# A change to a kernel

A Trainium2 kernel in raw Bass for eight cores. Each change is traced through the code before it is run; then its result is given, and at the end why.

## The inputs

From the reference program:

~~~python
D_MODEL = 2048
BATCH = 4
SEQ = 4096
DEPTH = 1
MLA_HEADS = 8
QK_NOPE_DIM = 128
QK_ROPE_DIM = 64
V_HEAD_DIM = 128
Q_LORA_RANK = 512
KV_LORA_RANK = 256
ROPE_THETA = 10000.0
Q_BLOCK = 128
DIL_PATTERNS = ((128, 1), (512, 4), (2048, 16))
DIL_GROUPS = 3
DIL_HEADS_PER_GROUP = 4
DIL_HEADS = DIL_GROUPS * DIL_HEADS_PER_GROUP
DIL_HEAD_DIM = 128
DIL_BLOCK = 128
ALIBI_MAX_BIAS = 8.0
D_FF = 5504
CONV_WIDTH = 3
NORM_EPS = 1e-6
MLA_Q_DIM = MLA_HEADS * (QK_NOPE_DIM + QK_ROPE_DIM)
MLA_KV_DIM = MLA_HEADS * (QK_NOPE_DIM + V_HEAD_DIM)
DIL_QKV_DIM = DIL_HEADS * DIL_HEAD_DIM
DIL_OUT_DIM = DIL_HEADS_PER_GROUP * DIL_HEAD_DIM
IN_SPLITS = (Q_LORA_RANK, KV_LORA_RANK, QK_ROPE_DIM, DIL_QKV_DIM, DIL_QKV_DIM, DIL_QKV_DIM, D_MODEL, D_MODEL)
D_IN = Q_LORA_RANK + KV_LORA_RANK + QK_ROPE_DIM + 3 * DIL_QKV_DIM + 2 * D_MODEL
kernel_name = 'hybrid_mla_dilated_convffn'
def setup_inputs(seed: int = 0) -> dict:
    key = jax.random.key(seed)
    ks = jax.random.split(key, 17)
    def w(k, shape, fan_in):
        return jax.random.normal(k, shape, jnp.float32) * (fan_in ** -0.5)
    def gain(k, shape):
        return 1.0 + 0.02 * jax.random.normal(k, shape, jnp.float32)
    return {
        'x': jax.random.normal(ks[0], (BATCH, SEQ, D_MODEL), jnp.float32),
        'attn_norm_g': gain(ks[1], (DEPTH, D_MODEL)),
        'w_in': w(ks[2], (DEPTH, D_MODEL, D_IN), D_MODEL),
        'b_gate': 0.02 * jax.random.normal(ks[3], (DEPTH, 2 * D_MODEL), jnp.float32),
        'q_norm_g': gain(ks[4], (DEPTH, Q_LORA_RANK)),
        'w_uq': w(ks[5], (DEPTH, Q_LORA_RANK, MLA_Q_DIM), Q_LORA_RANK),
        'kv_norm_g': gain(ks[6], (DEPTH, KV_LORA_RANK)),
        'w_ukv': w(ks[7], (DEPTH, KV_LORA_RANK, MLA_KV_DIM), KV_LORA_RANK),
        'w_o_mla': w(ks[8], (DEPTH, MLA_HEADS * V_HEAD_DIM, D_MODEL), MLA_HEADS * V_HEAD_DIM),
        'w_o_dil': w(ks[9], (DEPTH, DIL_OUT_DIM, D_MODEL), DIL_OUT_DIM),
        'w_out': w(ks[10], (DEPTH, D_MODEL, D_MODEL), D_MODEL),
        'ffn_norm_g': gain(ks[11], (DEPTH, D_MODEL)),
        'w_up': w(ks[12], (DEPTH, D_MODEL, 2 * D_FF), D_MODEL),
        'conv_w': w(ks[13], (DEPTH, CONV_WIDTH, 2 * D_FF), CONV_WIDTH),
        'conv_b': 0.02 * jax.random.normal(ks[14], (DEPTH, 2 * D_FF), jnp.float32),
        'w_down': w(ks[15], (DEPTH, D_FF, D_MODEL), D_FF),
        'final_norm_g': gain(ks[16], (D_MODEL,)),
    }
~~~

## The kernel

This version passes the check below. Parts that the changes do not touch are left out, as marked.

~~~python
import numpy as np
from contextlib import ExitStack
import concourse.bass as bass
import concourse.mybir as mybir
from concourse.bass_utils import run_bass_kernel_spmd
F32, BF16 = mybir.dt.float32, mybir.dt.bfloat16
AF = mybir.ActivationFunctionType
ALU = mybir.AluOpType
D = 2048
SEQ = 4096
NOWN = 2048
HALO0 = 2046
NEXT = NOWN + 2
D_FF = 5504
EPS = 1e-6
NEG = -30000.0
SC_MLA = 192.0 ** -0.5
SC_DIL = 128.0 ** -0.5
DILS = (1, 4, 16)
V_ATTN_G, V_FFN_G, V_FIN_G, V_Q_G, V_KV_G, V_BGATE, V_CONVB, V_CONVW, V_CTX, V_EPS, V_TINY, NVEC = \
    0, 16, 32, 48, 52, 54, 86, 172, 430, 431, 432, 433
DBG = {}
class T:
    __slots__ = ("name", "t", "lw", "rd")
    def __init__(self, name, t):
        self.name, self.t, self.lw, self.rd = name, t, None, []
class View:
    def __init__(self, parent, ap):
        self.p, self.t = parent, ap
    lw = property(lambda s: s.p.lw, lambda s, v: setattr(s.p, "lw", v))
    rd = property(lambda s: s.p.rd, lambda s, v: setattr(s.p, "rd", v))
class Op:
    __slots__ = ("eng", "fn", "reads", "writes", "dma", "key", "deps", "need_inc", "sem", "val",
                 "idx", "phase", "xdeps", "par")
    def __init__(self, eng, fn, reads, writes, dma, key, xdeps=None):
        self.eng, self.fn, self.reads, self.writes, self.dma, self.key = eng, fn, reads, writes, dma, key
        self.deps, self.need_inc, self.sem, self.val, self.xdeps = [], False, None, 0, xdeps or []
        self.par = False
class Prog:
    ENGS = ("pe", "act", "dve", "pool", "sp")
    def __init__(self, nc, es):
        self.nc, self.es = nc, es
        self.eobj = {"pe": nc.tensor, "act": nc.scalar, "dve": nc.vector, "pool": nc.gpsimd, "sp": nc.sync}
        self.esem = {e: es.enter_context(nc.semaphore("sem_" + e)) for e in self.ENGS}
        self.ecnt = {e: 0 for e in self.ENGS}
        self.ksem, self.kcnt = {}, {}
        self.waited = {e: {} for e in self.ENGS}
        self.ops, self.nops, self.phase = [], 0, 0
        self.last = {e: None for e in self.ENGS}
        self.pending_dma = []
        self.stores = []
        self.stats = {e: 0 for e in self.ENGS}
    def op(self, eng, fn, reads=(), writes=(), dma=False, key=None, xdeps=None):
        o = Op(eng, fn, list(reads), list(writes), dma, key, xdeps)
        o.idx, o.phase = self.nops, self.phase
        self.nops += 1
        self.ops.append(o)
        return o
    def dma(self, eng, out_ap, in_ap, reads=(), writes=(), key=None, par=False, **kw):
        assert key is not None
        o = self.op(eng, lambda E: E.dma_start(out=out_ap, in_=in_ap, **kw), reads, writes, True, key)
        o.par = par
        return o
    def _sem_for_key(self, key):
        if key not in self.ksem:
            self.ksem[key] = self.es.enter_context(self.nc.semaphore("k_" + key))
            self.kcnt[key] = 0
        return self.ksem[key]
    def end_phase(self):
# ... lines 70 to 115 left out
        for o in ops + bars:
            E = self.eobj[o.eng]
# ... lines 118 to 145 left out
class Ring:
    def __init__(self, tiles):
        self.tiles, self.i = tiles, 0
    def next(self):
        t = self.tiles[self.i % len(self.tiles)]
        self.i += 1
        return t
def build_program(stop_after=99, dbg=False):
    nc = bass.Bass("TRN2", target_bir_lowering=False)
    es = ExitStack()
    P = Prog(nc, es)
    def dram(name, shape, dt, kind):
        return nc.dram_tensor(name, list(shape), dt, kind=kind).ap()
    xT = dram("xT", [16, 128, 16, 256], F32, "ExternalInput")
    vecs_d = dram("vecs", [128, NVEC], F32, "ExternalInput")
    cos_d = dram("cosT", [64, SEQ], F32, "ExternalInput")
    sin_d = dram("sinT", [64, SEQ], F32, "ExternalInput")
    tri_d = dram("tri", [128, 128], F32, "ExternalInput")
    bm_d = dram("biasmat", [128, 12 * 2 * 128], F32, "ExternalInput")
    ident_d = dram("ident", [128, 128], F32, "ExternalInput")
    w_lat_d = dram("w_lat", [7, 128, 16 * 128], F32, "ExternalInput")
    w_dil_d = dram("w_dil", [36, 128, 16 * 128], F32, "ExternalInput")
    w_gate_d = dram("w_gate", [32, 128, 16 * 128], F32, "ExternalInput")
    w_uq_d = dram("w_uq", [16, 128, 4 * 128], F32, "ExternalInput")
    w_ukv_d = dram("w_ukv", [16, 128, 2 * 128], F32, "ExternalInput")
    w_omla_d = dram("w_omla", [16, 128, 8 * 128], F32, "ExternalInput")
    w_odil_d = dram("w_odil", [16, 128, 4 * 128], F32, "ExternalInput")
    w_out_d = dram("w_out", [16, 128, 16 * 128], F32, "ExternalInput")
    w_up_d = dram("w_up", [86, 128, 16 * 128], F32, "ExternalInput")
    w_dn0_d = dram("w_dn0", [16, 128, 22 * 128], F32, "ExternalInput")
    w_dn1_d = dram("w_dn1", [16, 128, 21 * 128], F32, "ExternalInput")
    outT = dram("outT", [4, 128, 16, 512], F32, "ExternalOutput")
    Hs = dram("Hs", [16, 128, 16, 256], BF16, "Internal")
    MOs = dram("MOs", [12, 128, NEXT], BF16, "Internal")
    Hs_T = T("Hs", None)
    MOs_T = T("MOs", None)
    def sb(ctx, name, shape, dt):
        return T(name, ctx.enter_context(nc.sbuf_tensor(name, list(shape), dt)))
    banks = [T("bank%d" % i, es.enter_context(nc.psum_tensor("bank%d" % i, [128, 512], F32))) for i in range(7)]
    tbank_t = es.enter_context(nc.psum_tensor("tbank", [128, 1024], BF16))
    tbank = T("tbank", tbank_t)
    tps = Ring([View(tbank, tbank_t[:, i * 128:(i + 1) * 128]) for i in range(8)])
    vecs = sb(es, "vecs_sb", [128, NVEC], F32)
    ones = sb(es, "ones_sb", [128, 128], BF16)
    tri = sb(es, "tri_sb", [128, 128], BF16)
    ident = sb(es, "ident_sb", [128, 128], BF16)
    P.dma("sp", vecs.t[:], vecs_d, writes=[vecs], key="c_vecs")
    P.dma("pool", tri.t[:], tri_d, writes=[tri], key="c_tri")
    P.dma("pool", ident.t[:], ident_d, writes=[ident], key="c_ident")
    P.op("dve", lambda E: E.memset(ones.t[:], 1.0), writes=[ones])
    ones32 = sb(es, "ones32_sb", [128, 128], F32)
    P.op("dve", lambda E: E.memset(ones32.t[:], 1.0), writes=[ones32])
    def dump(name, tile, shape2):
        d = dram("dbg_" + name, shape2, F32, "ExternalOutput")
        src = tile.t[:]
        if len(src.shape) == 3:
            d = d.rearrange("p (a b) -> p a b", a=src.shape[1])
        elif len(src.shape) == 4:
            d = d.rearrange("p (a b c) -> p a b c", a=src.shape[1], b=src.shape[2])
        P.dma("pool", d, src, reads=[tile], key="dbg_" + name)
    def sl(start, count, step):
        return slice(start, start + (count - 1) * step + 1, step)
    def vcol(c, n=128):
        return vecs.t[0:n, c:c + 1]
    def mm(out_T, out_ap, lhsT_ap, rhs_ap, start, stop, reads):
        P.op("pe", lambda E: E.matmul(out_ap, lhsT=lhsT_ap, rhs=rhs_ap, start=start, stop=stop),
             reads=reads, writes=[out_T])
    def act(out_T, out_ap, in_ap, func, reads, bias=None, scale=None):
        kw = {}
        if bias is not None:
            kw["bias"] = bias
        if scale is not None:
            kw["scale"] = scale
        P.op("act", lambda E: E.activation(out=out_ap, in_=in_ap, func=func, **kw), reads=reads, writes=[out_T])
    def tt(out_T, out_ap, in0, in1, op, reads, eng="dve"):
        P.op(eng, lambda E: E.tensor_tensor(out=out_ap, in0=in0, in1=in1, op=op), reads=reads, writes=[out_T])
    def stt(out_T, out_ap, in0, scalar, in1, op0, op1, reads):
        P.op("dve", lambda E: E.scalar_tensor_tensor(out=out_ap, in0=in0, scalar=scalar, in1=in1, op0=op0, op1=op1),
             reads=reads, writes=[out_T])
    def ts(out_T, out_ap, in0, s1, s2, op0, op1, reads):
        if s2 is None:
            P.op("dve", lambda E: E.tensor_scalar(out=out_ap, in0=in0, scalar1=s1, scalar2=None, op0=op0),
                 reads=reads, writes=[out_T])
        else:
            P.op("dve", lambda E: E.tensor_scalar(out=out_ap, in0=in0, scalar1=s1, scalar2=s2, op0=op0, op1=op1),
                 reads=reads, writes=[out_T])
    def recip(out_T, ap, reads):
        P.op("dve", lambda E: E.reciprocal(out=ap, in_=ap), reads=reads, writes=[out_T])
    def rstd_from_ss(ss_T, n, rs_T, inv_dim):
        act(rs_T, rs_T.t[:, 0:n], ss_T.t[:, 0:n], AF.Ln, [ss_T, vecs], bias=vcol(V_EPS), scale=inv_dim)
        act(rs_T, rs_T.t[:, 0:n], rs_T.t[:, 0:n], AF.Exp, [rs_T], scale=-0.5)
    TW = 256
    lat = ExitStack()
    cqn = sb(lat, "cqn", [128, 4, NEXT], BF16)
    ckvn = sb(lat, "ckvn", [128, 2, SEQ], BF16)
    kpe = sb(lat, "kpe", [64, SEQ], BF16)
    with ExitStack() as ph:
        wl = [sb(ph, "wl%d" % i, [128, 16, 128], BF16) for i in range(7)]
        for i in range(7):
            P.dma("pool", wl[i].t[:], w_lat_d[i].rearrange("p (k m) -> p k m", m=128), writes=[wl[i]], key="wl%d" % i)
        xr = Ring([sb(ph, "x1_%d" % i, [128, 16, TW], F32) for i in range(3)])
        sqr = Ring([sb(ph, "sq1_%d" % i, [128, 16, TW], BF16) for i in range(2)])
        hr = Ring([sb(ph, "h1_%d" % i, [128, 16, TW], BF16) for i in range(4)])
        rsr = Ring([sb(ph, "rs1_%d" % i, [128, TW], F32) for i in range(5)])
        raw = Ring([sb(ph, "raw1_%d" % i, [128, 4, TW], F32) for i in range(2)])
        sqs = Ring([sb(ph, "sqs1_%d" % i, [128, 4, TW], BF16) for i in range(2)])
        csr = Ring([sb(ph, "cs1_%d" % i, [64, 2, TW], F32) for i in range(4)])
        tmr = Ring([sb(ph, "tm1_%d" % i, [64, 2, TW], F32) for i in range(2)])
        pb = Ring(banks[0:5])
        ssb = Ring(banks[5:7])
        def stage_n(j):
            t0 = j * TW
            jt, jo = t0 // 512, t0 % 512
            xt = xr.next()
            P.dma("sp", xt.t[:], xT[j], writes=[xt], key="x1_%d" % (j % 3))
            cs = csr.next()
            P.dma("sp", cs.t[:, 0, :], cos_d[:, t0:t0 + TW], writes=[cs], key="cs1a_%d" % (j % 4))
            P.dma("sp", cs.t[:, 1, :], sin_d[:, t0:t0 + TW], writes=[cs], key="cs1b_%d" % (j % 4))
            sq = sqr.next()
            act(sq, sq.t[:], xt.t[:], AF.Square, [xt])
            ss = ssb.next()
            for kc in range(16):
                mm(ss, ss.t[:, 0:TW], ones.t[:], sq.t[:, kc, :], kc == 0, kc == 15, [ones, sq])
            rs = rsr.next()
            rstd_from_ss(ss, TW, rs, 1.0 / D)
            ht = hr.next()
            for kc in range(16):
                stt(ht, ht.t[:, kc, :], xt.t[:, kc, :], vcol(V_ATTN_G + kc), rs.t[:, 0:TW], ALU.mult, ALU.mult, [xt, rs, vecs])
            P.dma("pool", Hs[j], ht.t[:], reads=[ht], key="h1_%d" % (j % 4))
            return ht, cs
        def stage_l(j, ht, cs):
            t0 = j * TW
            def latent(chunks, gcol, nfeat, dst, dst_col, c0, n):
                rw, sqq = raw.next(), sqs.next()
                for ci, ch in enumerate(chunks):
                    b = pb.next()
                    for kc in range(16):
                        mm(b, b.t[:, 0:n], wl[ch].t[:, kc, :], ht.t[:, kc, c0:c0 + n], kc == 0, kc == 15, [wl[ch], ht])
                    act(rw, rw.t[:, ci, 0:n], b.t[:, 0:n], AF.Copy, [b])
                    act(sqq, sqq.t[:, ci, 0:n], b.t[:, 0:n], AF.Square, [b])
                s2 = ssb.next()
                for ci in range(len(chunks)):
                    mm(s2, s2.t[:, 0:n], ones.t[:], sqq.t[:, ci, 0:n], ci == 0, ci == len(chunks) - 1, [ones, sqq])
                r2 = rsr.next()
                rstd_from_ss(s2, n, r2, 1.0 / nfeat)
                for ci in range(len(chunks)):
                    stt(dst, dst.t[:, ci, dst_col:dst_col + n], rw.t[:, ci, 0:n], vcol(gcol + ci), r2.t[:, 0:n],
                        ALU.mult, ALU.mult, [rw, r2, vecs])
            if t0 + TW > HALO0:
                c0 = max(HALO0 - t0, 0)
                latent([0, 1, 2, 3], V_Q_G, 512, cqn, t0 + c0 - HALO0, c0, TW - c0)
            latent([4, 5], V_KV_G, 256, ckvn, t0, 0, TW)
            ba, bb = pb.next(), pb.next()
            for kc in range(16):
                mm(ba, ba.t[0:64, 0:TW], wl[6].t[:, kc, 0:64], ht.t[:, kc, :], kc == 0, kc == 15, [wl[6], ht])
            for kc in range(16):
                mm(bb, bb.t[0:64, 0:TW], wl[6].t[:, kc, 64:128], ht.t[:, kc, :], kc == 0, kc == 15, [wl[6], ht])
            tm = tmr.next()
            tt(tm, tm.t[:, 0, :], ba.t[0:64, 0:TW], cs.t[:, 0, :], ALU.mult, [ba, cs])
            tt(tm, tm.t[:, 1, :], bb.t[0:64, 0:TW], cs.t[:, 1, :], ALU.mult, [bb, cs])
            tt(kpe, kpe.t[:, t0:t0 + TW], tm.t[:, 0, :], tm.t[:, 1, :], ALU.add, [tm])
        NT1 = SEQ // TW
        LOOK1 = 2
        staged = [stage_n(j) for j in range(LOOK1)]
        for j in range(NT1):
            if j + LOOK1 < NT1:
                staged.append(stage_n(j + LOOK1))
            stage_l(j, *staged.pop(0))
        if dbg and stop_after == 1:
            dump("cqn", cqn, [128, 4 * NEXT])
            dump("ckvn", ckvn, [128, 2 * SEQ])
            dump("kpe", kpe, [64, SEQ])
        P.end_phase()
    if stop_after == 1:
        return nc, es, P
    QG = [(HALO0, 2)] + [(NOWN + 512 * i, 512) for i in range(4)]
    with ExitStack() as ph:
# ... lines 323 to 325 left out
        P.dma("pool", wuq_all.t[:], w_uq_d.rearrange("o p (k m) -> p o k m", m=128), writes=[wuq_all], key="wuq")
        wuq = [View(wuq_all, wuq_all.t[:, i]) for i in range(16)]
        wukv = [View(wukv_all, wukv_all.t[:, i]) for i in range(16)]
        cosq = sb(ph, "cosq", [64, NEXT], F32)
        sinq = sb(ph, "sinq", [64, NEXT], F32)
        P.dma("sp", cosq.t[:], cos_d[:, HALO0:SEQ], writes=[cosq], key="cosq")
        P.dma("sp", sinq.t[:], sin_d[:, HALO0:SEQ], writes=[sinq], key="sinq")
        khr = Ring([sb(ph, "kh%d" % i, [128, SEQ], BF16) for i in range(2)])
        vhr = Ring([sb(ph, "vh%d" % i, [128, SEQ], BF16) for i in range(2)])
        qnr = Ring([sb(ph, "qn%d" % i, [128, NEXT], BF16) for i in range(2)])
        qpr = Ring([sb(ph, "qp%d" % i, [64, NEXT], BF16) for i in range(2)])
        ptr = Ring([sb(ph, "pt%d" % i, [128, 512], BF16) for i in range(8)])
        tmr = Ring([sb(ph, "tm2_%d" % i, [64, 2, 512], F32) for i in range(2)])
        rzr = Ring([sb(ph, "rz%d" % i, [128, 512], F32) for i in range(2)])
        osr = Ring([sb(ph, "os%d" % i, [128, 512], BF16) for i in range(2)])
        pb = Ring(banks[0:3])
        ob = Ring([(banks[3], banks[4]), (banks[5], banks[6])])
        pend, LOOK = [], 6
        for h in range(8):
            wk, wv, wqn, wqp = wukv[2 * h], wukv[2 * h + 1], wuq[2 * h], wuq[2 * h + 1]
            Kh, Vh, qn, qp = khr.next(), vhr.next(), qnr.next(), qpr.next()
            for tg in range(8):
                b = pb.next()
                for kc in range(2):
                    mm(b, b.t[:, :], wk.t[:, kc, :], ckvn.t[:, kc, tg * 512:(tg + 1) * 512], kc == 0, kc == 1, [wk, ckvn])
                act(Kh, Kh.t[:, tg * 512:(tg + 1) * 512], b.t[:, :], AF.Copy, [b])
            for tg in range(8):
                b = pb.next()
                for i in range(4):
                    tb = tg * 4 + i
                    for kc in range(2):
                        mm(b, b.t[:, i * 128:(i + 1) * 128], ckvn.t[:, kc, tb * 128:(tb + 1) * 128], wv.t[:, kc, :],
                           kc == 0, kc == 1, [wv, ckvn])
                act(Vh, Vh.t[:, tg * 512:(tg + 1) * 512], b.t[:, :], AF.Copy, [b])
            for (q0, n) in QG:
                c0 = q0 - HALO0
                b = pb.next()
                for kc in range(4):
                    mm(b, b.t[:, 0:n], wqn.t[:, kc, :], cqn.t[:, kc, c0:c0 + n], kc == 0, kc == 3, [wqn, cqn])
                act(qn, qn.t[:, c0:c0 + n], b.t[:, 0:n], AF.Copy, [b])
                ba, bb = pb.next(), pb.next()
                for kc in range(4):
                    mm(ba, ba.t[0:64, 0:n], wqp.t[:, kc, 0:64], cqn.t[:, kc, c0:c0 + n], kc == 0, kc == 3, [wqp, cqn])
                for kc in range(4):
                    mm(bb, bb.t[0:64, 0:n], wqp.t[:, kc, 64:128], cqn.t[:, kc, c0:c0 + n], kc == 0, kc == 3, [wqp, cqn])
                tm = tmr.next()
                tt(tm, tm.t[:, 0, 0:n], ba.t[0:64, 0:n], cosq.t[:, c0:c0 + n], ALU.mult, [ba, cosq])
                tt(tm, tm.t[:, 1, 0:n], bb.t[0:64, 0:n], sinq.t[:, c0:c0 + n], ALU.mult, [bb, sinq])
                tt(qp, qp.t[:, c0:c0 + n], tm.t[:, 0, 0:n], tm.t[:, 1, 0:n], ALU.add, [tm])
            for (q0, n) in QG:
                kb_last = (q0 + n - 1) // 128
                Ob, Zb = ob.next()
                for kb in range(kb_last + 1):
                    k0 = kb * 128
                    qlo = max(q0, k0)
                    nn = q0 + n - qlo
                    cl = qlo - HALO0
                    S = pb.next()
                    mm(S, S.t[:, 0:nn], Kh.t[:, k0:k0 + 128], qn.t[:, cl:cl + nn], True, False, [Kh, qn])
                    mm(S, S.t[:, 0:nn], kpe.t[0:64, k0:k0 + 128], qp.t[0:64, cl:cl + nn], False, True, [kpe, qp])
                    Pt = ptr.next()
                    act(Pt, Pt.t[:, 0:nn], S.t[:, 0:nn], AF.Exp, [S, vecs],
                        bias=(vcol(V_CTX) if k0 < NOWN else None), scale=SC_MLA)
                    if qlo < k0 + 128:
                        m = min(q0 + n, k0 + 128) - qlo
                        off = qlo - k0
                        tt(Pt, Pt.t[:, 0:m], Pt.t[:, 0:m], tri.t[:, off:off + m], ALU.mult, [Pt, tri])
                    def stage_b(Ob=Ob, Zb=Zb, Vh=Vh, Pt=Pt, k0=k0, qlo=qlo, q0=q0, n=n, nn=nn, kb=kb, kb_last=kb_last, h=h):
                        mm(Ob, Ob.t[:, qlo - q0:n], Vh.t[:, k0:k0 + 128], Pt.t[:, 0:nn], kb == 0, kb == kb_last, [Vh, Pt])
                        mm(Zb, Zb.t[:, qlo - q0:n], ones.t[:], Pt.t[:, 0:nn], kb == 0, kb == kb_last, [ones, Pt])
                        if kb == kb_last:
                            rz, osb = rzr.next(), osr.next()
                            act(rz, rz.t[:, 0:n], Zb.t[:, 0:n], AF.Ln, [Zb, vecs], bias=vcol(V_TINY))
                            act(rz, rz.t[:, 0:n], rz.t[:, 0:n], AF.Exp, [rz], scale=-1.0)
                            tt(osb, osb.t[:, 0:n], Ob.t[:, 0:n], rz.t[:, 0:n], ALU.mult, [Ob, rz])
                            P.dma("sp", MOs[h][:, q0 - HALO0:q0 - HALO0 + n], osb.t[:, 0:n], reads=[osb],
                                  key="os%d" % ((osr.i - 1) % 2))
                    pend.append(stage_b)
                    while len(pend) > LOOK:
                        pend.pop(0)()
        while pend:
            pend.pop(0)()
        P.end_phase()
    if stop_after == 2:
        with ExitStack() as ph:
            mo_dbg = sb(ph, "mo_dbg", [128, 12, NEXT], BF16)
            P.dma("sp", mo_dbg.t[:], MOs.rearrange("c p t -> p c t"), writes=[mo_dbg], key="modbg")
            dump("mo", mo_dbg, [128, 12 * NEXT])
            P.end_phase()
        return nc, es, P
    lat.close()
    with ExitStack() as ph:
        bm = sb(ph, "bm", [128, 12, 256], F32)
        hr = Ring([sb(ph, "h3_%d" % i, [128, 2, 16, 256], BF16) for i in range(2)])
        wr = Ring([sb(ph, "w3_%d" % i, [128, 16, 128], BF16) for i in range(12)])
        qT = [sb(ph, "dq%d" % g, [128, 2560], BF16) for g in range(3)]
        KBASE = (1536, 1024, 0)
        kT = [sb(ph, "dk%d" % g, [128, SEQ - KBASE[g]], BF16) for g in range(3)]
        vT = [sb(ph, "dv%d" % g, [128, SEQ - KBASE[g]], BF16) for g in range(3)]
        Uacc = sb(ph, "uacc", [128, NEXT], F32)
        Zacc = sb(ph, "zacc", [128, NEXT], F32)
        dout = sb(ph, "dout", [128, NEXT], BF16)
        vbr = Ring([sb(ph, "vb%d" % i, [128, 128], BF16) for i in range(24)])
        ptr = Ring([sb(ph, "pt3_%d" % i, [128, 256], BF16) for i in range(10)])
        tmr = Ring([sb(ph, "tm3_%d" % i, [128, 256], F32) for i in range(4)])
        pb = Ring(banks[0:4])
        sring = Ring(banks[0:3])
        ob = Ring([(banks[3], banks[4]), (banks[5], banks[6])])
        pend, LOOK = [], 6
        wcnt = [0]
        def prefetch(s):
            wt = {}
            for kind in range(3):
                for g in range(3):
                    w = wr.next()
                    mo = kind * 12 + g * 4 + s
                    P.dma("pool", w.t[:], w_dil_d[mo].rearrange("p (k m) -> p k m", m=128), writes=[w],
                          key="w3_%d" % (wcnt[0] % 12))
                    wcnt[0] += 1
                    wt[(kind, g)] = w
            hts = [load_h(0), load_h(1)]
            return wt, hts
        def load_h(j):
            ht = hr.next()
            P.dma("sp", ht.t[:], Hs[2 * j:2 * j + 2].rearrange("a p k t -> p a k t"), writes=[ht], key="h3_%d" % ((hr.i - 1) % 2))
            return ht
        pf = prefetch(0)
        P.dma("sp", bm.t[:], bm_d.rearrange("p (h c) -> p h c", h=12), writes=[bm], key="bm")
        for s in range(4):
# ... lines 455 to 477 left out
            for g in range(3):
# ... lines 479 to 504 left out
                for (r, n, qa, qb, has_prev) in units:
# ... lines 506 to 510 left out
                    S = sring.next()
# ... lines 512 to 531 left out
                    us = qtok - HALO0
                    def stage_b(vbs=vbs, Pt=Pt, nq=nq, us=us, g=g, dil=dil):
                        Ob, Zb = ob.next()
                        for i, (vb, which) in enumerate(vbs):
                            mm(Ob, Ob.t[:, 0:nq], vb.t[:], Pt.t[:, which * 128:which * 128 + nq], i == 0, i == len(vbs) - 1, [vb, Pt])
                        for i, (vb, which) in enumerate(vbs):
                            mm(Zb, Zb.t[:, 0:nq], ones.t[:], Pt.t[:, which * 128:which * 128 + nq], i == 0, i == len(vbs) - 1,
                               [ones, Pt])
                        u_ap = Uacc.t[:, sl(us, nq, dil)]
                        z_ap = Zacc.t[:, sl(us, nq, dil)]
                        if g == 0:
                            P.op("dve", lambda E, o=u_ap, i=Ob.t[:, 0:nq]: E.tensor_copy(out=o, in_=i), reads=[Ob], writes=[Uacc])
                            P.op("dve", lambda E, o=z_ap, i=Zb.t[:, 0:nq]: E.tensor_copy(out=o, in_=i), reads=[Zb], writes=[Zacc])
                        else:
                            tt(Uacc, u_ap, Ob.t[:, 0:nq], u_ap, ALU.add, [Ob, Uacc])
                            tt(Zacc, z_ap, Zb.t[:, 0:nq], z_ap, ALU.add, [Zb, Zacc])
# ... lines 548 to 566 left out
    with ExitStack() as ph:
        NC = 514
# ... lines 569 to 578 left out
        tmr = Ring([sb(ph, "tm4_%d" % i, [128, NC], F32) for i in range(4)])
# ... lines 580 to 583 left out
        pb = Ring(banks[0:5])
        wc = [0, 0]
        def wload(dram_ap, kcn):
            w = wr.next()
            P.dma("pool", w.t[:, 0:kcn, :], dram_ap.rearrange("p (k m) -> p k m", m=128), writes=[w],
                  key="w4_%d" % (wc[0] % 8))
            wc[0] += 1
            return w
        sqr = Ring([sb(ph, "sq4_%d" % i, [128, NC], BF16) for i in range(3)])
        ss_main, ss_halo = banks[5], banks[6]
        def load_h_mo(it):
            jt = (NOWN + it * 512) // 256
            P.dma("sp", hs.t[:, :, 2:258], Hs[jt], writes=hsc, key="h4", par=True)
            P.dma("sp", hs.t[:, :, 258:NC], Hs[jt + 1], writes=hsc, key="h4", par=True)
            if it == 0:
                P.dma("sp", hs.t[:, :, 0:2], Hs[7][:, :, 254:256], writes=hsc, key="h4", par=True)
            P.dma("sp", mo.t[:, :, 2:NC], MOs[:, :, 2 + it * 512:2 + (it + 1) * 512].rearrange("c p t -> p c t"),
                  writes=[mo], key="mo4")
            if it == 0:
                P.dma("sp", mo.t[:, :, 0:2], MOs[:, :, 0:2].rearrange("c p t -> p c t"), writes=[mo], key="mo4")
        def load_x(it):
            jt = (NOWN + it * 512) // 256
            P.dma("sp", xs.t[:, :, 2:258], xT[jt], writes=[xs], key="x4")
            P.dma("sp", xs.t[:, :, 258:NC], xT[jt + 1], writes=[xs], key="x4")
            if it == 0:
                P.dma("sp", xs.t[:, :, 0:2], xT[7][:, :, 254:256], writes=[xs], key="x4")
        load_h_mo(0)
        load_x(0)
        for it in range(4):
            segs = ([(0, 2)] if it == 0 else []) + [(2, 512)]
            lo = segs[0][0]
            def linear(w, kcn, rhs_T, rhs_of_kc):
                outs = []
                for (c, n) in segs:
                    b = pb.next()
                    for kc in range(kcn):
                        rT = rhs_T[kc] if isinstance(rhs_T, list) else rhs_T
                        mm(b, b.t[:, 0:n], w.t[:, kc, :], rhs_of_kc(kc, c, n), kc == 0, kc == kcn - 1, [w, rT])
                    outs.append((b, c, n))
                return outs
            def sumsq_then(m, lagq, seglist):
                sq = sqr.next()
                c_lo = seglist[0][0]
                act(sq, sq.t[:, c_lo:NC], xs.t[:, m, c_lo:NC], AF.Square, [xs])
                def emit(m=m, sq=sq):
                    for (c, n) in seglist:
                        sbk = ss_halo if n == 2 else ss_main
                        mm(sbk, sbk.t[:, 0:n], ones.t[:], sq.t[:, c:c + n], m == 0, m == 15, [ones, sq])
                lagq.append(emit)
                while len(lagq) > 1:
                    lagq.pop(0)()
            def rstd_cols(rs, seglist):
                for (c, n) in seglist:
                    sbk = ss_halo if n == 2 else ss_main
                    act(rs, rs.t[:, c:c + n], sbk.t[:, 0:n], AF.Ln, [sbk, vecs], bias=vcol(V_EPS), scale=1.0 / D)
                    act(rs, rs.t[:, c:c + n], rs.t[:, c:c + n], AF.Exp, [rs], scale=-0.5)
# ... lines 640 to 729 left out
def _wtile(W):
    K, M = W.shape
    return np.ascontiguousarray(W.reshape(K // 128, 128, M // 128, 128).transpose(2, 1, 0, 3)).reshape(M // 128, 128, (K // 128) * 128)
def _pvec(v):
    return np.asarray(v, np.float32).reshape(-1, 128).T
def _constants():
    tri = (np.arange(128)[:, None] <= np.arange(128)[None, :]).astype(np.float32)
    ident = np.eye(128, dtype=np.float32)
    slopes = (2.0 ** (-8.0 * np.arange(1, 13, dtype=np.float32) / 12.0)).astype(np.float32)
    k = np.arange(128, dtype=np.float32)[:, None]
    q = np.arange(128, dtype=np.float32)[None, :]
    bm = np.zeros((128, 12, 2, 128), np.float32)
    for g in range(3):
        for s in range(4):
            hd = g * 4 + s
            sl = slopes[hd] * DILS[g]
            bm[:, hd, 0, :] = np.where(k <= q, -sl * (q - k), NEG)
            bm[:, hd, 1, :] = np.where(k >= q, -sl * (q + 128.0 - k), NEG)
    return tri, ident, bm.reshape(128, -1)
def _rope_tables(half):
    pos = np.arange(SEQ, dtype=np.float64) - (0.0 if half == 1 else float(NOWN))
    pos = np.maximum(pos, 0.0)
    inv_freq = 10000.0 ** (-np.arange(0, 64, 2, dtype=np.float64) / 64.0)
    ang = pos[None, :] * inv_freq[:, None]
    c, s = np.cos(ang).astype(np.float32), np.sin(ang).astype(np.float32)
    return np.concatenate([c, c], 0), np.concatenate([-s, s], 0)
_CACHE = {}
def kernel(x, attn_norm_g, w_in, b_gate, q_norm_g, w_uq, kv_norm_g, w_ukv, w_o_mla, w_o_dil, w_out, ffn_norm_g,
           w_up, conv_w, conv_b, w_down, final_norm_g):
    f = lambda a: np.asarray(a, np.float32)
    x, w_in, w_uq, w_ukv = f(x), f(w_in)[0], f(w_uq)[0], f(w_ukv)[0]
    swap = np.concatenate([np.arange(32, 64), np.arange(0, 32)])
    w_lat = _wtile(np.concatenate([w_in[:, 0:832], w_in[:, 768:832][:, swap]], 1))
    w_dil = _wtile(w_in[:, 832:5440])
    w_gate = _wtile(w_in[:, 5440:9536])
    uq = w_uq.reshape(512, 8, 192)
    uq_ext = np.concatenate([uq[:, :, 0:128], uq[:, :, 128:192], uq[:, :, 128:192][:, :, swap]], 2).reshape(512, 8 * 256)
    shared = {
        "w_lat": w_lat, "w_dil": w_dil, "w_gate": w_gate, "w_uq": _wtile(uq_ext), "w_ukv": _wtile(w_ukv),
        "w_omla": _wtile(f(w_o_mla)[0]), "w_odil": _wtile(f(w_o_dil)[0]), "w_out": _wtile(f(w_out)[0]),
        "w_up": _wtile(f(w_up)[0]), "w_dn0": _wtile(f(w_down)[0][0:2816]), "w_dn1": _wtile(f(w_down)[0][2816:]),
    }
    tri, ident, bm = _constants()
    shared.update({"tri": tri, "ident": ident, "biasmat": bm})
    vec_common = np.concatenate([
        _pvec(f(attn_norm_g)[0]), _pvec(f(ffn_norm_g)[0]), _pvec(f(final_norm_g)), _pvec(f(q_norm_g)[0]),
        _pvec(f(kv_norm_g)[0]), _pvec(f(b_gate)[0]), _pvec(f(conv_b)[0]),
        f(conv_w)[0].reshape(3, 86, 128).transpose(2, 0, 1).reshape(128, 258)], 1)
    in_maps = []
    for c in range(8):
        b, half = c // 2, c % 2
        if half == 1:
            xl = x[b]
        else:
            xl = np.concatenate([np.zeros((NOWN, D), np.float32), x[b, :NOWN]], 0)
        xt = np.ascontiguousarray(xl.reshape(16, 256, 16, 128).transpose(0, 3, 2, 1))
        extra = np.zeros((128, 3), np.float32)
        extra[:, 0] = 0.0 if half == 1 else NEG
        extra[:, 1] = EPS
        extra[:, 2] = 1e-18
        cosT, sinT = _rope_tables(half)
        m = dict(shared)
        m.update({"xT": xt, "vecs": np.ascontiguousarray(np.concatenate([vec_common, extra], 1)), "cosT": cosT, "sinT": sinT})
        in_maps.append(m)
    if _CACHE.get("maps_only"):
        return in_maps
    if "nc" not in _CACHE:
        _CACHE["nc"] = build_program()
    nc = _CACHE["nc"][0]
# ... lines 799 to 806 left out
~~~

## The check

Each version is built for the chip and then run in the instruction-level simulator with its race detector on. The run must end, and the outputs must be finite and agree with the reference within bounds. A version can fail by a data race, a semaphore race, a deadlock, NaN or inf, wrong values, a read of memory that it has not written, or a refusal by the build. The simulator fills memory that was never written with NaN and refuses most reads of bytes that still belong to an earlier tile.

## Change 1, to the kernel above

~~~diff
--- before.py
+++ after.py
@@ -163,6 +163,7 @@
     tri_d = dram("tri", [128, 128], F32, "ExternalInput")
     bm_d = dram("biasmat", [128, 12 * 2 * 128], F32, "ExternalInput")
     ident_d = dram("ident", [128, 128], F32, "ExternalInput")
+    fold_d = dram("fold", [128, 128], F32, "ExternalInput")
     w_lat_d = dram("w_lat", [7, 128, 16 * 128], F32, "ExternalInput")
     w_dil_d = dram("w_dil", [36, 128, 16 * 128], F32, "ExternalInput")
     w_gate_d = dram("w_gate", [32, 128, 16 * 128], F32, "ExternalInput")
@@ -181,7 +182,9 @@
     MOs_T = T("MOs", None)
     def sb(ctx, name, shape, dt):
         return T(name, ctx.enter_context(nc.sbuf_tensor(name, list(shape), dt)))
-    banks = [T("bank%d" % i, es.enter_context(nc.psum_tensor("bank%d" % i, [128, 512], F32))) for i in range(7)]
+    wide = [es.enter_context(nc.psum_tensor("wide%d" % i, [128, 1024], F32)) for i in range(3)]
+    banks = [T("bank%d" % i, wide[i // 2][:, (i % 2) * 512:(i % 2) * 512 + 512]) for i in range(6)]
+    banks.append(T("bank6", es.enter_context(nc.psum_tensor("bank6", [128, 512], F32))[:]))
     tbank_t = es.enter_context(nc.psum_tensor("tbank", [128, 1024], BF16))
     tbank = T("tbank", tbank_t)
     tps = Ring([View(tbank, tbank_t[:, i * 128:(i + 1) * 128]) for i in range(8)])
@@ -193,8 +196,8 @@
     P.dma("pool", tri.t[:], tri_d, writes=[tri], key="c_tri")
     P.dma("pool", ident.t[:], ident_d, writes=[ident], key="c_ident")
     P.op("dve", lambda E: E.memset(ones.t[:], 1.0), writes=[ones])
-    ones32 = sb(es, "ones32_sb", [128, 128], F32)
-    P.op("dve", lambda E: E.memset(ones32.t[:], 1.0), writes=[ones32])
+    fold = sb(es, "fold_sb", [128, 128], F32)
+    P.dma("sp", fold.t[:], fold_d, writes=[fold], key="c_fold")
     def dump(name, tile, shape2):
         d = dram("dbg_" + name, shape2, F32, "ExternalOutput")
         src = tile.t[:]
@@ -207,8 +210,9 @@
         return slice(start, start + (count - 1) * step + 1, step)
     def vcol(c, n=128):
         return vecs.t[0:n, c:c + 1]
-    def mm(out_T, out_ap, lhsT_ap, rhs_ap, start, stop, reads):
-        P.op("pe", lambda E: E.matmul(out_ap, lhsT=lhsT_ap, rhs=rhs_ap, start=start, stop=stop),
+    def mm(out_T, out_ap, lhsT_ap, rhs_ap, start, stop, reads, shared=False):
+        kw = {"skip_group_check": True} if shared else {}
+        P.op("pe", lambda E: E.matmul(out_ap, lhsT=lhsT_ap, rhs=rhs_ap, start=start, stop=stop, **kw),
              reads=reads, writes=[out_T])
     def act(out_T, out_ap, in_ap, func, reads, bias=None, scale=None):
         kw = {}
@@ -238,7 +242,7 @@
     lat = ExitStack()
     cqn = sb(lat, "cqn", [128, 4, NEXT], BF16)
     ckvn = sb(lat, "ckvn", [128, 2, SEQ], BF16)
-    kpe = sb(lat, "kpe", [64, SEQ], BF16)
+    kpe = sb(lat, "kpe", [128, SEQ], BF16)
     with ExitStack() as ph:
         wl = [sb(ph, "wl%d" % i, [128, 16, 128], BF16) for i in range(7)]
         for i in range(7):
@@ -249,8 +253,9 @@
         rsr = Ring([sb(ph, "rs1_%d" % i, [128, TW], F32) for i in range(5)])
         raw = Ring([sb(ph, "raw1_%d" % i, [128, 4, TW], F32) for i in range(2)])
         sqs = Ring([sb(ph, "sqs1_%d" % i, [128, 4, TW], BF16) for i in range(2)])
-        csr = Ring([sb(ph, "cs1_%d" % i, [64, 2, TW], F32) for i in range(4)])
-        tmr = Ring([sb(ph, "tm1_%d" % i, [64, 2, TW], F32) for i in range(2)])
+        csr = Ring([sb(ph, "cs1_%d" % i, [128, TW], F32) for i in range(4)])
+        tmr = Ring([sb(ph, "tm1_%d" % i, [128, TW], F32) for i in range(2)])
+        folds = []
         pb = Ring(banks[0:5])
         ssb = Ring(banks[5:7])
         def stage_n(j):
@@ -259,8 +264,8 @@
             xt = xr.next()
             P.dma("sp", xt.t[:], xT[j], writes=[xt], key="x1_%d" % (j % 3))
             cs = csr.next()
-            P.dma("sp", cs.t[:, 0, :], cos_d[:, t0:t0 + TW], writes=[cs], key="cs1a_%d" % (j % 4))
-            P.dma("sp", cs.t[:, 1, :], sin_d[:, t0:t0 + TW], writes=[cs], key="cs1b_%d" % (j % 4))
+            P.dma("sp", cs.t[0:64, :], cos_d[:, t0:t0 + TW], writes=[cs], key="cs1a_%d" % (j % 4))
+            P.dma("sp", cs.t[64:128, :], sin_d[:, t0:t0 + TW], writes=[cs], key="cs1b_%d" % (j % 4))
             sq = sqr.next()
             act(sq, sq.t[:], xt.t[:], AF.Square, [xt])
             ss = ssb.next()
@@ -295,15 +300,16 @@
                 c0 = max(HALO0 - t0, 0)
                 latent([0, 1, 2, 3], V_Q_G, 512, cqn, t0 + c0 - HALO0, c0, TW - c0)
             latent([4, 5], V_KV_G, 256, ckvn, t0, 0, TW)
-            ba, bb = pb.next(), pb.next()
+            ba = pb.next()
             for kc in range(16):
-                mm(ba, ba.t[0:64, 0:TW], wl[6].t[:, kc, 0:64], ht.t[:, kc, :], kc == 0, kc == 15, [wl[6], ht])
-            for kc in range(16):
-                mm(bb, bb.t[0:64, 0:TW], wl[6].t[:, kc, 64:128], ht.t[:, kc, :], kc == 0, kc == 15, [wl[6], ht])
+                mm(ba, ba.t[:, 0:TW], wl[6].t[:, kc, :], ht.t[:, kc, :], kc == 0, kc == 15, [wl[6], ht])
             tm = tmr.next()
-            tt(tm, tm.t[:, 0, :], ba.t[0:64, 0:TW], cs.t[:, 0, :], ALU.mult, [ba, cs])
-            tt(tm, tm.t[:, 1, :], bb.t[0:64, 0:TW], cs.t[:, 1, :], ALU.mult, [bb, cs])
-            tt(kpe, kpe.t[:, t0:t0 + TW], tm.t[:, 0, :], tm.t[:, 1, :], ALU.add, [tm])
+            tt(tm, tm.t[:], ba.t[:, 0:TW], cs.t[:], ALU.mult, [ba, cs])
+            def fold_in(tm=tm, t0=t0):
+                b = pb.next()
+                mm(b, b.t[:, 0:TW], fold.t[:], tm.t[:], True, True, [fold, tm])
+                act(kpe, kpe.t[:, t0:t0 + TW], b.t[:, 0:TW], AF.Copy, [b])
+            folds.append(fold_in)
         NT1 = SEQ // TW
         LOOK1 = 2
         staged = [stage_n(j) for j in range(LOOK1)]
@@ -311,6 +317,10 @@
             if j + LOOK1 < NT1:
                 staged.append(stage_n(j + LOOK1))
             stage_l(j, *staged.pop(0))
+            while len(folds) > 1:
+                folds.pop(0)()
+        while folds:
+            folds.pop(0)()
         if dbg and stop_after == 1:
             dump("cqn", cqn, [128, 4 * NEXT])
             dump("ckvn", ckvn, [128, 2 * SEQ])
@@ -326,85 +336,151 @@
         P.dma("pool", wuq_all.t[:], w_uq_d.rearrange("o p (k m) -> p o k m", m=128), writes=[wuq_all], key="wuq")
         wuq = [View(wuq_all, wuq_all.t[:, i]) for i in range(16)]
         wukv = [View(wukv_all, wukv_all.t[:, i]) for i in range(16)]
-        cosq = sb(ph, "cosq", [64, NEXT], F32)
-        sinq = sb(ph, "sinq", [64, NEXT], F32)
-        P.dma("sp", cosq.t[:], cos_d[:, HALO0:SEQ], writes=[cosq], key="cosq")
-        P.dma("sp", sinq.t[:], sin_d[:, HALO0:SEQ], writes=[sinq], key="sinq")
+        csq = sb(ph, "csq", [128, NEXT], F32)
+        P.dma("sp", csq.t[0:64, :], cos_d[:, HALO0:SEQ], writes=[csq], key="cosq")
+        P.dma("sp", csq.t[64:128, :], sin_d[:, HALO0:SEQ], writes=[csq], key="sinq")
+        VP = 136
         khr = Ring([sb(ph, "kh%d" % i, [128, SEQ], BF16) for i in range(2)])
-        vhr = Ring([sb(ph, "vh%d" % i, [128, SEQ], BF16) for i in range(2)])
+        vhr = Ring([sb(ph, "vh%d" % i, [128, 32, VP], BF16) for i in range(2)])
         qnr = Ring([sb(ph, "qn%d" % i, [128, NEXT], BF16) for i in range(2)])
-        qpr = Ring([sb(ph, "qp%d" % i, [64, NEXT], BF16) for i in range(2)])
-        ptr = Ring([sb(ph, "pt%d" % i, [128, 512], BF16) for i in range(8)])
-        tmr = Ring([sb(ph, "tm2_%d" % i, [64, 2, 512], F32) for i in range(2)])
-        rzr = Ring([sb(ph, "rz%d" % i, [128, 512], F32) for i in range(2)])
-        osr = Ring([sb(ph, "os%d" % i, [128, 512], BF16) for i in range(2)])
-        pb = Ring(banks[0:3])
-        ob = Ring([(banks[3], banks[4]), (banks[5], banks[6])])
-        pend, LOOK = [], 6
-        for h in range(8):
+        qpr = Ring([sb(ph, "qp%d" % i, [128, NEXT], BF16) for i in range(2)])
+        ptr = Ring([sb(ph, "pt%d" % i, [128, 1024], BF16) for i in range(5)])
+        zrr = Ring([sb(ph, "zr%d" % i, [128, 4], F32) for i in range(2)])
+        onr = Ring([sb(ph, "on%d" % i, [128, 4, 128], BF16) for i in range(2)])
+        osr = Ring([sb(ph, "os%d" % i, [128, 512], BF16) for i in range(3)])
+        for v in vhr.tiles:
+            P.op("dve", lambda E, v=v: E.memset(v.t[:, :, 128:129], 1.0), writes=[v])
+        Ow = wide[2][:].rearrange("p (s c) -> p s c", c=256)
+        Ob = (banks[4], banks[5])
+        sring = Ring([(wide[0], banks[0], banks[1]), (wide[1], banks[2], banks[3])])
+        def head_units(h, pr):
             wk, wv, wqn, wqp = wukv[2 * h], wukv[2 * h + 1], wuq[2 * h], wuq[2 * h + 1]
             Kh, Vh, qn, qp = khr.next(), vhr.next(), qnr.next(), qpr.next()
-            for tg in range(8):
-                b = pb.next()
+            units = []
+            def k_unit(tg):
+                b = pr.next()
                 for kc in range(2):
                     mm(b, b.t[:, :], wk.t[:, kc, :], ckvn.t[:, kc, tg * 512:(tg + 1) * 512], kc == 0, kc == 1, [wk, ckvn])
-                act(Kh, Kh.t[:, tg * 512:(tg + 1) * 512], b.t[:, :], AF.Copy, [b])
-            for tg in range(8):
-                b = pb.next()
+                P.op("dve", lambda E: E.tensor_copy(out=Kh.t[:, tg * 512:(tg + 1) * 512], in_=b.t[:, :]), reads=[b], writes=[Kh])
+            def v_unit(tg):
+                b = pr.next()
                 for i in range(4):
                     tb = tg * 4 + i
                     for kc in range(2):
                         mm(b, b.t[:, i * 128:(i + 1) * 128], ckvn.t[:, kc, tb * 128:(tb + 1) * 128], wv.t[:, kc, :],
                            kc == 0, kc == 1, [wv, ckvn])
-                act(Vh, Vh.t[:, tg * 512:(tg + 1) * 512], b.t[:, :], AF.Copy, [b])
-            for (q0, n) in QG:
-                c0 = q0 - HALO0
-                b = pb.next()
+                P.op("dve", lambda E: E.tensor_copy(out=Vh.t[:, tg * 4:tg * 4 + 4, 0:128],
+                                                    in_=b.t[:, :].rearrange("p (a b) -> p a b", b=128)), reads=[b], writes=[Vh])
+            def qn_unit(c0, n):
+                b = pr.next()
                 for kc in range(4):
                     mm(b, b.t[:, 0:n], wqn.t[:, kc, :], cqn.t[:, kc, c0:c0 + n], kc == 0, kc == 3, [wqn, cqn])
-                act(qn, qn.t[:, c0:c0 + n], b.t[:, 0:n], AF.Copy, [b])
-                ba, bb = pb.next(), pb.next()
+                P.op("dve", lambda E: E.tensor_copy(out=qn.t[:, c0:c0 + n], in_=b.t[:, 0:n]), reads=[b], writes=[qn])
+            def qp_unit(c0, n):
+                b = pr.next()
                 for kc in range(4):
-                    mm(ba, ba.t[0:64, 0:n], wqp.t[:, kc, 0:64], cqn.t[:, kc, c0:c0 + n], kc == 0, kc == 3, [wqp, cqn])
-                for kc in range(4):
-                    mm(bb, bb.t[0:64, 0:n], wqp.t[:, kc, 64:128], cqn.t[:, kc, c0:c0 + n], kc == 0, kc == 3, [wqp, cqn])
-                tm = tmr.next()
-                tt(tm, tm.t[:, 0, 0:n], ba.t[0:64, 0:n], cosq.t[:, c0:c0 + n], ALU.mult, [ba, cosq])
-                tt(tm, tm.t[:, 1, 0:n], bb.t[0:64, 0:n], sinq.t[:, c0:c0 + n], ALU.mult, [bb, sinq])
-                tt(qp, qp.t[:, c0:c0 + n], tm.t[:, 0, 0:n], tm.t[:, 1, 0:n], ALU.add, [tm])
+                    mm(b, b.t[:, 0:n], wqp.t[:, kc, :], cqn.t[:, kc, c0:c0 + n], kc == 0, kc == 3, [wqp, cqn])
+                tt(qp, qp.t[:, c0:c0 + n], b.t[:, 0:n], csq.t[:, c0:c0 + n], ALU.mult, [b, csq])
+            for tg in range(8):
+                units.append(lambda tg=tg: k_unit(tg))
             for (q0, n) in QG:
-                kb_last = (q0 + n - 1) // 128
-                Ob, Zb = ob.next()
-                for kb in range(kb_last + 1):
-                    k0 = kb * 128
-                    qlo = max(q0, k0)
-                    nn = q0 + n - qlo
-                    cl = qlo - HALO0
-                    S = pb.next()
-                    mm(S, S.t[:, 0:nn], Kh.t[:, k0:k0 + 128], qn.t[:, cl:cl + nn], True, False, [Kh, qn])
-                    mm(S, S.t[:, 0:nn], kpe.t[0:64, k0:k0 + 128], qp.t[0:64, cl:cl + nn], False, True, [kpe, qp])
+                units.append(lambda c0=q0 - HALO0, n=n: qn_unit(c0, n))
+                units.append(lambda c0=q0 - HALO0, n=n: qp_unit(c0, n))
+            for tg in range(8):
+                units.append(lambda tg=tg: v_unit(tg))
+            return (Kh, Vh, qn, qp), units
+        def s_block(Sb, s_ap, Kh, qn, qp, k0, cl, nn):
+            mm(Sb, s_ap, Kh.t[:, k0:k0 + 128], qn.t[:, cl:cl + nn], True, False, [Kh, qn])
+            mm(Sb, s_ap, kpe.t[:, k0:k0 + 128], qp.t[:, cl:cl + nn], False, True, [kpe, qp])
+        later = []
+        def finish(h, c0, n, nq):
+            zr, on, os_ = zrr.next(), onr.next(), osr.next()
+            os_key = "os%d" % ((osr.i - 1) % 3)
+            ns = (n + 127) // 128
+            P.op("dve", lambda E: E.tensor_scalar(out=zr.t[0:nq, 0:ns], in0=Ow[0:nq, 0:ns, 128], scalar1=vcol(V_TINY, nq),
+                                                  scalar2=None, op0=ALU.add), reads=[Ob[0], Ob[1], vecs], writes=[zr])
+            P.op("dve", lambda E: E.reciprocal(out=zr.t[0:nq, 0:ns], in_=zr.t[0:nq, 0:ns]), reads=[zr], writes=[zr])
+            P.op("dve", lambda E: E.tensor_tensor(out=on.t[0:nq, 0:ns, :], in0=Ow[0:nq, 0:ns, 0:128],
+                                                  in1=zr.t[0:nq, 0:ns].unsqueeze(2).to_broadcast([nq, ns, 128]), op=ALU.mult),
+                 reads=[Ob[0], Ob[1], zr], writes=[on])
+            def out():
+                for j in range(ns):
+                    P.op("pe", lambda E, j=j: E.transpose(tbank_t[:, j * 128:j * 128 + nq], on.t[0:nq, j, :], ident.t[0:nq, 0:nq]),
+                         reads=[on, ident], writes=[tbank])
+                P.op("dve", lambda E: E.tensor_copy(out=os_.t[:, 0:n], in_=tbank_t[:, 0:n]), reads=[tbank], writes=[os_])
+                P.dma("sp", MOs[h][:, c0:c0 + n], os_.t[:, 0:n], reads=[os_], key=os_key)
+            later.append([2, out])
+        cur, units = head_units(0, Ring([banks[0], banks[1], banks[2], banks[3], banks[6]]))
+        for u in units:
+            u()
+        pend, LAG = [], 2
+        for h in range(8):
+            Kh, Vh, qn, qp = cur
+            nxt, fill = head_units(h + 1, Ring([banks[6]])) if h < 7 else (None, [])
+            stepn, total = 0, 55
+            def step_end():
+                nonlocal stepn
+                stepn += 1
+                for e in later:
+                    e[0] -= 1
+                while later and later[0][0] <= 0:
+                    later.pop(0)[1]()
+                while fill and len(fill) * total > 26 * (total - stepn):
+                    fill.pop(0)()
+                while len(pend) > LAG:
+                    pend.pop(0)()
+            for (q0, n) in QG[1:]:
+                c0 = q0 - HALO0
+                nfull = q0 // 128
+                for kb in range(0, nfull + 4, 2):
+                    sw, s0, s1 = sring.next()
                     Pt = ptr.next()
-                    act(Pt, Pt.t[:, 0:nn], S.t[:, 0:nn], AF.Exp, [S, vecs],
-                        bias=(vcol(V_CTX) if k0 < NOWN else None), scale=SC_MLA)
-                    if qlo < k0 + 128:
-                        m = min(q0 + n, k0 + 128) - qlo
-                        off = qlo - k0
-                        tt(Pt, Pt.t[:, 0:m], Pt.t[:, 0:m], tri.t[:, off:off + m], ALU.mult, [Pt, tri])
-                    def stage_b(Ob=Ob, Zb=Zb, Vh=Vh, Pt=Pt, k0=k0, qlo=qlo, q0=q0, n=n, nn=nn, kb=kb, kb_last=kb_last, h=h):
-                        mm(Ob, Ob.t[:, qlo - q0:n], Vh.t[:, k0:k0 + 128], Pt.t[:, 0:nn], kb == 0, kb == kb_last, [Vh, Pt])
-                        mm(Zb, Zb.t[:, qlo - q0:n], ones.t[:], Pt.t[:, 0:nn], kb == 0, kb == kb_last, [ones, Pt])
-                        if kb == kb_last:
-                            rz, osb = rzr.next(), osr.next()
-                            act(rz, rz.t[:, 0:n], Zb.t[:, 0:n], AF.Ln, [Zb, vecs], bias=vcol(V_TINY))
-                            act(rz, rz.t[:, 0:n], rz.t[:, 0:n], AF.Exp, [rz], scale=-1.0)
-                            tt(osb, osb.t[:, 0:n], Ob.t[:, 0:n], rz.t[:, 0:n], ALU.mult, [Ob, rz])
-                            P.dma("sp", MOs[h][:, q0 - HALO0:q0 - HALO0 + n], osb.t[:, 0:n], reads=[osb],
-                                  key="os%d" % ((osr.i - 1) % 2))
+                    parts = []
+                    for j, Sb in ((0, s0), (1, s1)):
+                        k0 = (kb + j) * 128
+                        off = max(k0 - q0, 0)
+                        s_block(Sb, Sb.t[:, off:512], Kh, qn, qp, k0, c0 + off, 512 - off)
+                        parts.append((kb + j, j, off))
+                    bias = vcol(V_CTX) if kb * 128 < NOWN else None
+                    kw = {"bias": bias} if bias is not None else {}
+                    if kb < nfull:
+                        P.op("act", lambda E, sw=sw, Pt=Pt, kw=kw: E.activation(out=Pt.t[:], in_=sw[:], func=AF.Exp, scale=SC_MLA, **kw),
+                             reads=[s0, s1, vecs], writes=[Pt])
+                    else:
+                        for (k, j, off) in parts:
+                            act(Pt, Pt.t[:, 512 * j + off:512 * j + 512], sw[:, 512 * j + off:512 * j + 512], AF.Exp,
+                                [s0, s1], scale=SC_MLA)
+                        for (k, j, off) in parts:
+                            tt(Pt, Pt.t[:, 512 * j + off:512 * j + off + 128], Pt.t[:, 512 * j + off:512 * j + off + 128],
+                               tri.t[:], ALU.mult, [Pt, tri])
+                    def stage_b(Pt=Pt, Vh=Vh, parts=parts, nfull=nfull, h=h, c0=c0):
+                        for (k, j, off) in parts:
+                            for sub in range(off // 128, 4):
+                                mm(Ob[sub // 2], Ow[:, sub, 0:129], Pt.t[:, 512 * j + sub * 128:512 * j + sub * 128 + 128],
+                                   Vh.t[:, k, 0:129], k == 0 and sub % 2 == 0, k == nfull + sub, [Vh, Pt], shared=True)
+                        if parts[-1][0] == nfull + 3:
+                            finish(h, c0, 512, 128)
                     pend.append(stage_b)
-                    while len(pend) > LOOK:
-                        pend.pop(0)()
+                    step_end()
+            sw, s0, s1 = sring.next()
+            Pt = ptr.next()
+            for kb in range(16):
+                s_block(s0, s0.t[:, 2 * kb:2 * kb + 2], Kh, qn, qp, kb * 128, 0, 2)
+            act(Pt, Pt.t[:, 0:32], s0.t[:, 0:32], AF.Exp, [s0, vecs], bias=vcol(V_CTX), scale=SC_MLA)
+            tt(Pt, Pt.t[:, 30:32], Pt.t[:, 30:32], tri.t[:, 126:128], ALU.mult, [Pt, tri])
+            def halo_b(Pt=Pt, Vh=Vh, h=h):
+                for kb in range(16):
+                    mm(Ob[0], Ow[0:2, 0, 0:129], Pt.t[:, 2 * kb:2 * kb + 2], Vh.t[:, kb, 0:129], kb == 0, kb == 15, [Vh, Pt])
+                finish(h, 0, 2, 2)
+            pend.append(halo_b)
+            step_end()
+            while fill:
+                fill.pop(0)()
+            cur = nxt
         while pend:
             pend.pop(0)()
+        while later:
+            later.pop(0)[1]()
         P.end_phase()
     if stop_after == 2:
         with ExitStack() as ph:
@@ -770,7 +846,8 @@
         "w_up": _wtile(f(w_up)[0]), "w_dn0": _wtile(f(w_down)[0][0:2816]), "w_dn1": _wtile(f(w_down)[0][2816:]),
     }
     tri, ident, bm = _constants()
-    shared.update({"tri": tri, "ident": ident, "biasmat": bm})
+    fold = (np.arange(128)[:, None] % 64 == np.arange(128)[None, :] % 64).astype(np.float32)
+    shared.update({"tri": tri, "ident": ident, "biasmat": bm, "fold": fold})
     vec_common = np.concatenate([
         _pvec(f(attn_norm_g)[0]), _pvec(f(ffn_norm_g)[0]), _pvec(f(final_norm_g)), _pvec(f(q_norm_g)[0]),
         _pvec(f(kv_norm_g)[0]), _pvec(f(b_gate)[0]), _pvec(f(conv_b)[0]),
~~~

### Trace

1. The diff, in order:
 - `fold_d` input and `fold` [128,128] F32 tile; `ones32` removed.
 - Three `wide` PSUM tensors [128,1024] F32; `banks[0..5]` become slices of them and bank6 stays separate.
 - `mm` gains `shared`, which passes `skip_group_check`.
 - `kpe` becomes [128, SEQ]. In phase 1, `cs` and `tm` are [128, TW], one 128-row product replaces two, and a deferred `fold_in` writes `kpe`.
 - Phase 2: `csq`, `Vh` [128,32,136] with a ones column, 1024-wide `Pt`, `Ow` over banks 4 and 5, `head_units` as filler, `finish` with transposes through `tbank`, and a halo step.
 - Host: `fold` matrix.

2. PSUM space. Each `wide` is 4096 B per partition, two banks; three of them plus bank6 plus `tbank` (1024 bf16 = 2048 B) make exactly 8. `banks[1]` is `wide[0][:, 512:1024]`, byte 2048, a bank boundary. `.t` is now an access pattern, and the printed uses slice it as before. The printed lines never use `ones32`; the left-out ones cannot be checked here.

3. Fold arithmetic. `wl[6]` columns 0:64 are the raw rope features and 64:128 the swapped ones; `cs` rows 0:64 hold cos and 64:128 sin. `fold[k,m]` is 1 where k%64 == m%64, so kpe[m] = tm[m%64] + tm[m%64+64], duplicated on both halves. Then `qp` holds a·cos over b·sin, unsummed, and the 128-row product gives kpe·(a cos + b sin). This equals the old score. Both fold operands are F32 in SBUF and the output is 256 fp32 columns, within one bank.

4. Can `tm` be overwritten before its fold? `tmr` has two slots. Trip 0 queues fold 0; trip 1 queues fold 1, then emits fold 0; trip 2 takes slot 0 after fold 0 is already emitted. Trip 15 leaves one, drained by `while folds`. The reuse is a tracked write after read.

5. Shared accumulation in `Ow`. Sub s starts at byte 1024·s, and 129 columns (516 B) stay within a bank: subs 0,1 in bank 4, 2,3 in bank 5. At k=0 only subs 0 and 2 start. By the Trainium skill's PSUM page, the start clears the bits of the whole bank over the written quadrants, here all four; sub 1's first matmul then finds clear bits and overwrites. Does sub 0's start ever come after sub 1's partial sum? Only k=0 starts, and sub 0 precedes sub 1 there, so no partial sum is lost. Later k accumulate on disjoint columns.

6. Block bounds. For q0=2048, nfull=16 and kb runs 0,2,…,18. At kb=14 the pair is k=14,15, both below NOWN, so one bias serves both. At kb=16 the offs are 0 and 128; at kb=18, 256 and 384. `stage_b` uses subs from off//128, so unwritten `Pt` columns are not read. Stops fall at k=16,17,18,19 for subs 0 to 3. The last group has nfull=28 and runs to kb=30. The full-pair ACT reads 1024 columns that two complete `s_block` pairs wrote; its reads name s0 and s1. Diagonal activations cover only written columns, and `tri` masks each 128-square.

7. Halo. Sixteen groups of two columns go to s0, each finished before the next start, so clearing bits harms no open sum. `Pt[:, 30:32]` takes `tri[:,126:128]`, right for queries 2046 and 2047 in block 15. The output `Ow[0:2,0,0:129]` starts at kb=0 and stops at 15. On half 0 every exponential is zero; Z + 1e-18 inverts to 1e18, and 0·1e18 is 0, finite.

8. `finish`. Its PSUM reads each have one PSUM tensor input with an SBUF broadcast or pointer scalar, legal on VectorE. `zr` is [nq,ns] from column 128, the ones column, which the memset wrote and `v_unit` (0:128 only) leaves alone. Transposes are bf16 into bf16 `tbank`; K=nq, and the output is [128,nq]. With nq=2 the run is even and 4-byte aligned, as the PSUM page wants for 2-byte transposes. Readers list Ob[0] and Ob[1], so the next group's k=0 matmul has both as tracked dependencies.

9. Is head h's `Vh` overwritten while pending? In loop h the filler writes the buffer of head h−1, whose last two stages remain in `pend`. They pop at steps 1 and 2. Filler units are 8 K, 10 q, then 8 V: one pops at step 1, since 26·55 > 26·54, and the first V unit needs about step 38. All score matmuls of h−1 are already emitted, so K and q overwrites follow them. Steps total 10+12+14+16+1=53, and the condition at 53 forces an empty filler.

10. Other rings. `Pt` has 5 slots with lag 2, so reader emission precedes reuse by three steps. Finishes fall at head steps 1 and 2 (last group, halo), and their outs at 3 and 4; `on` has two slots and the next finish is about step 12. `os` has three slots with keys matching `(osr.i - 1) % 3`. The closing loops drain `pend`, then `later`. Could the single filler bank6 form a cycle? Each unit is PE then DVE in one emitted program order, and each dependency points backwards, so no cycle arises.

11. Closures and space. Lambdas in units capture per-call locals, loop-bound ones use defaults, and `nonlocal stepn` finds it in `build_program`. Phase 2 trades cosq, sinq, tm and rz away for less than it adds, so space shrinks. DMA pairs on `cs` and `csq` both name the tile as written, which orders them; `end_phase`, which turns these into waits, is partly left out.

12. Weighing. No fault was found. The riskiest new access is the shared accumulation without a start for sub 1 and sub 3, closed by `k == 0 and sub % 2 == 0` with sub ascending. Remaining doubt is the builder's acceptance of `skip_group_check` and of the chained broadcast, and the unseen lines. The forecast is a pass.

Verdict before the run: it passes the check (chance of passing: 85 in 100).

### Result

The version passed the check. It also gave the right result on a Trainium2 chip.

## Why change 1 passed

A near version failed with a semaphore race:

~~~text
SemaphoreRace: SP (I-4764) increments semaphore 136:k_os1 from 16 to 32 and is not ordered after DVE (I-4788)'s wait for it >= 16, which can be met by SP (I-4061) (incremented it to 16) and also by this update: on hardware the wait may pass after either.
~~~

From that version to this one:

~~~diff
--- before.py
+++ after.py
@@ -396,4 +396,5 @@
         def finish(h, c0, n, nq):
             zr, on, os_ = zrr.next(), onr.next(), osr.next()
+            os_key = "os%d" % ((osr.i - 1) % 3)
             ns = (n + 127) // 128
             P.op("dve", lambda E: E.tensor_scalar(out=zr.t[0:nq, 0:ns], in0=Ow[0:nq, 0:ns, 128], scalar1=vcol(V_TINY, nq),
@@ -408,5 +409,5 @@
                          reads=[on, ident], writes=[tbank])
                 P.op("dve", lambda E: E.tensor_copy(out=os_.t[:, 0:n], in_=tbank_t[:, 0:n]), reads=[tbank], writes=[os_])
-                P.dma("sp", MOs[h][:, c0:c0 + n], os_.t[:, 0:n], reads=[os_], key="os%d" % ((osr.i - 1) % 3))
+                P.dma("sp", MOs[h][:, c0:c0 + n], os_.t[:, 0:n], reads=[os_], key=os_key)
             later.append([2, out])
         cur, units = head_units(0, Ring([banks[0], banks[1], banks[2], banks[3], banks[6]]))
~~~

The place most easily broken is the deferred store in `finish`. `out` is queued with `later.append([2, out])` and runs two steps later. The last 512-column group of any head but the final one finishes at step 1 of the next head, and the halo at step 2; their stores follow at steps 3 and 4. So `osr.next()` has advanced again before the first store is emitted.

`os_key` is computed inside `finish`, beside `osr.next()`, so every store keeps the semaphore of its own slot. In head 0 the five slots are 0, 1, 2, 0, 1, and so are the keys.

The near version evaluated `(osr.i - 1) % 3` inside `out`. The fourth group's store, from slot 0, then saw `osr.i` equal to 5 and used `os1`. That fits the message: I-4061 is likely the second group's store, I-4764 the fourth's, and I-4788 likely the halo's copy into slot 1, waiting for slot 1's earlier store at 16. Either store can bring `k_os1` to 16.

The rule is the message's own. The Trainium skill's DMA page agrees: two DMAs in flight on one semaphore can satisfy each other's wait. The near version on a chip is not run.

The trace in hindsight. Step 10 comes nearest: it has the finishes at steps 1 and 2, the outs at 3 and 4, and keys matching slots. It does not ask when the key is evaluated, which is what separates the two versions; step 12 names the shared accumulation as riskiest instead.

Step 9's "about step 38" is 39: 8·55 = 440 exceeds 26·16 = 416 but not 26·17 = 442. Step 11's "for less than it adds" is false: leaving aside `qp`, whose bytes per partition stay the same, the replaced or resized phase 2 tiles fall from 55,312 to 41,000 bytes per partition.

Steps 2 and 11 rested partly on left-out lines. The result settles the build's acceptance of `skip_group_check` and the broadcast operand, and the removal of `ones32`.

To carry over. When a store from a ring buffer is deferred into a closure, check that its semaphore key is fixed when the slot is taken, and count how many `next()` calls come before the closure runs.
